# A change to a kernel

A Trainium2 kernel in Tile. Each change is traced through the code before it is run; then its result is given, and at the end why.

## The inputs

From the reference program:

~~~python
D_MODEL = 1024
BATCH = 1
SEQ = 512
DEPTH = 2
DEC_BATCH = 1
DEC_SEQ = 32
PAST_LEN = 512
CHUNK = 64
D_CONV = 1024
CONV_W = 3
N_HEADS = 16
QK_NOPE = 64
QK_ROPE = 32
V_HEAD = 64
Q_LORA = 384
KV_LORA = 256
D_FF = 2816
ROPE_THETA = 10000.0
EPS = 1e-6
Q_BLOCK = 128
ATTN_SCALE = (QK_NOPE + QK_ROPE) ** -0.5
NEG_INF = -1e30
D_IN = 3 * D_CONV + Q_LORA + KV_LORA + QK_ROPE + 2 * D_MODEL
kernel_name = "hybrid_shortconv_mla_stream_step"
_drawn_inputs = setup_inputs
def setup_inputs(seed: int = 0) -> dict:
    key = jax.random.key(seed)
    ks = jax.random.split(key, 24)
    f32 = jnp.float32
    def nrm(k, shape, scale):
        return jax.random.normal(k, shape, f32) * scale
    def gain(k, n):
        return 1.0 + 0.05 * jax.random.normal(k, (DEPTH, n), f32)
    return {
        "x_prompt": nrm(ks[0], (BATCH, SEQ, D_MODEL), 1.0),
        "x_sample": nrm(ks[1], (DEC_BATCH, DEC_SEQ, D_MODEL), 1.0),
        "state_conv": nrm(ks[2], (DEPTH, DEC_BATCH, CONV_W - 1, D_CONV), 1.0),
        "cache_ckv": nrm(ks[3], (DEPTH, DEC_BATCH, PAST_LEN, KV_LORA), 1.0),
        "cache_krope": nrm(ks[4], (DEPTH, DEC_BATCH, PAST_LEN, QK_ROPE), 1.0),
        "w_in": nrm(ks[5], (DEPTH, D_MODEL, D_IN), D_MODEL ** -0.5),
        "norm_attn_pre": gain(ks[6], D_MODEL),
        "norm_attn_post": gain(ks[7], D_MODEL),
        "norm_q": gain(ks[8], Q_LORA),
        "norm_kv": gain(ks[9], KV_LORA),
        "w_uq": nrm(ks[10], (DEPTH, Q_LORA, N_HEADS * (QK_NOPE + QK_ROPE)), Q_LORA ** -0.5),
        "w_ukv": nrm(ks[11], (DEPTH, KV_LORA, N_HEADS * (QK_NOPE + V_HEAD)), KV_LORA ** -0.5),
        "conv_w": nrm(ks[12], (DEPTH, CONV_W, D_CONV), CONV_W ** -0.5),
        "w_conv_out": nrm(ks[13], (DEPTH, D_CONV, D_MODEL), D_CONV ** -0.5),
        "w_attn_out": nrm(ks[14], (DEPTH, N_HEADS * V_HEAD, D_MODEL), (N_HEADS * V_HEAD) ** -0.5),
        "w_merge": nrm(ks[15], (DEPTH, D_MODEL, D_MODEL), D_MODEL ** -0.5),
        "norm_ffn_pre": gain(ks[16], D_MODEL),
        "norm_ffn_post": gain(ks[17], D_MODEL),
        "w_gate_up": nrm(ks[18], (DEPTH, D_MODEL, 2 * D_FF), D_MODEL ** -0.5),
        "w_down": nrm(ks[19], (DEPTH, D_FF, D_MODEL), D_FF ** -0.5),
    }
def setup_inputs(seed=0):
    import zlib
    import numpy as np
    out = dict(_drawn_inputs(seed))
    spreads = {}
    factors = {'norm_q': 7.212}
    for name, (base, spread) in spreads.items():
        noise = np.random.default_rng([zlib.crc32(name.encode()), seed]).standard_normal(out[name].shape)
        drawn = base * np.exp(spread * noise) if base else spread * noise
        out[name] = __import__('jax').numpy.asarray(drawn.astype(out[name].dtype))
    for name, factor in factors.items():
        out[name] = (out[name] * factor).astype(out[name].dtype)
    return out
~~~

## The kernel

This version passes the check below.

~~~python
from contextlib import ExitStack
import concourse.bass as bass
import concourse.tile as tile
from concourse import mybir
from concourse._compat import with_exitstack
F32 = mybir.dt.float32
F32R = mybir.dt.float32r
I32 = mybir.dt.int32
AF = mybir.ActivationFunctionType
ALU = mybir.AluOpType
AX = mybir.AxisListType
P = 128
NL = 2
T = 544
TH = 272
NP = 512
NS = 32
PB = NP - TH
NC = 8
FFC = 22
EPS = 1e-6
QSCALE2 = 96.0
GO = {"attn_pre": 0, "attn_post": 8, "ffn_pre": 16, "ffn_post": 24, "q": 32, "kv": 35, "conv": 37}
NG = 61
TB3 = (0, 128, 144)
SHUF = [(i + 16) % 32 for i in range(32)]
@with_exitstack
def kernel_body(
    ctx: ExitStack,
    tc: tile.TileContext,
    x0: bass.AP,
    hist: bass.AP,
    gains: bass.AP,
    rope: bass.AP,
    ident_d: bass.AP,
    mask_d: bass.AP,
    ckv_n: bass.AP,
    ckv_t: bass.AP,
    krope_t: bass.AP,
    w_in: bass.AP,
    w_a: bass.AP,
    w_b: bass.AP,
    w_mix: bass.AP,
    w_gu: bass.AP,
    w_dn: bass.AP,
    w_ukt: bass.AP,
    w_uv: bass.AP,
    y_out: bass.AP,
    conv_out: bass.AP,
    ckv_out: bass.AP,
    kr_out: bass.AP,
):
    nc = tc.nc
    pe, dve, act, pool = nc.tensor, nc.vector, nc.scalar, nc.gpsimd
    const = ctx.enter_context(tc.tile_pool(name="const", bufs=1))
    rawp = ctx.enter_context(tc.tile_pool(name="rawp", bufs=1))
    wp = ctx.enter_context(tc.tile_pool(name="wp", bufs=1))
    bp = ctx.enter_context(tc.tile_pool(name="bp", bufs=17))
    tp = ctx.enter_context(tc.tile_pool(name="tp", bufs=6))
    sp = ctx.enter_context(tc.tile_pool(name="sp", bufs=6))
    psp = ctx.enter_context(tc.tile_pool(name="psp", bufs=1, space=bass.MemoryType.PSUM))
    dramp = ctx.enter_context(tc.tile_pool(name="dramp", bufs=1, space=bass.MemoryType.DRAM))
    uid = [0]
    def nm(s):
        uid[0] += 1
        return f"{s}_{uid[0]}"
    def blk(shape, dt=F32, s="b"):
        return bp.tile(shape, dt, tag="b", name=nm(s))
    def tmp(shape, dt=F32, s="t"):
        return tp.tile(shape, dt, tag="t", name=nm(s))
    def small(shape, dt=F32, s="s"):
        return sp.tile(shape, dt, tag="s", name=nm(s))
    def tiny(shape, s="y"):
        return sp.tile(shape, F32, tag="y", name=nm(s), bufs=16)
    wide = [False]
    turn = [0]
    cnt = {}
    def ring(key, n):
        cnt[key] = cnt.get(key, -1) + 1
        return f"{key}{cnt[key] % n}"
    def bank(tag):
        t = ring(tag, {"d": 3, "s": 2, "t": 2, "v": 1}[tag])
        return psp.tile([P, 512], F32, tag=t, name=nm("ps_" + t))
    def psd(n=512):
        tag = "d"
        if wide[0]:
            tag = "dstdstd"[turn[0] % 7]
            turn[0] += 1
        return bank(tag)[:, :n]
    def f32(ap):
        return ap.bitcast(F32)
    ident = const.tile([P, P], F32, name="ident")
    ones = const.tile([P, P], F32, name="ones")
    cosT = const.tile([P, T], F32, name="cosT")
    sinT = const.tile([P, T], F32, name="sinT")
    gn = const.tile([P, NL, NG], F32, name="gn")
    histt = const.tile([P, NL, NC, 2], F32, name="histt")
    nc.gpsimd.dma_start(ident, ident_d)
    nc.gpsimd.dma_start(gn, gains)
    dve.memset(ones, 1.0)
    x_mid = [dramp.tile([2, P, NC, TH], F32, name=f"x_mid{l}") for l in range(NL)]
    x_end = dramp.tile([2, P, NC, TH], F32, name="x_end")
    def g(l, key, c):
        return gn[:, l, GO[key] + c : GO[key] + c + 1]
    def split(hi, lo, src, eng_hi=None):
        act.copy(hi, src)
        dve.tensor_sub(lo, src, f32(hi))
    def prep(src, width, big=False):
        raw = rawp.tile([P, 1024], F32, tag=ring("raw", 2), name=nm("raw"))
        nc.sync.dma_start(raw[:, :width], src)
        w = blk([P, 2, 1024], F32R, "w") if big else wp.tile([P, 2, 1024], F32R, tag=ring("w", 3), name=nm("w"))
        split(w[:, 0, :width], w[:, 1, :width], raw[:, :width])
        return w
    def mm3(ps, whi, wlo, xhi, xlo, first, last):
        pe.matmul(ps, lhsT=wlo, rhs=xhi, start=first, stop=False)
        pe.matmul(ps, lhsT=whi, rhs=xlo, start=False, stop=False)
        pe.matmul(ps, lhsT=whi, rhs=xhi, start=False, stop=last)
    def dense(ps, w, rhs, nk, off=0, k0=0, first=True, last=True):
        for k in range(nk):
            o = off + k * P
            mm3(ps, w[:, 0, o : o + P], w[:, 1, o : o + P], rhs[0][:, k0 + k, :], rhs[1][:, k0 + k, :],
                first and k == 0, last and k == nk - 1)
    class Acc:
        def __init__(self):
            self.t = None
            self.q = []
        def square(self, src):
            sq = small([P, TH], s="sq")
            act.activation(sq, src, AF.Square)
            self.q.append(sq)
        def merge(self):
            sq = self.q.pop(0)
            if self.t is None:
                self.t = sq
            else:
                n = small([P, TH], s="acc")
                dve.tensor_add(n, self.t, sq)
                self.t = n
        def add(self, src):
            self.square(src)
            self.merge()
    def rsqrt_cols(accs):
        n = 3 * len(accs)
        ps = psd(n)
        v = tiny([P, 12], "v")[:, :n]
        for i, (acc, scale, eps) in enumerate(accs):
            for b, o in enumerate(TB3):
                pe.matmul(ps[:, 3 * i + b : 3 * i + b + 1], lhsT=acc.t[:, o : o + P], rhs=ones[:, 0:1], start=True, stop=True)
        for i, (acc, scale, eps) in enumerate(accs):
            dve.tensor_scalar(v[:, 3 * i : 3 * i + 3], ps[:, 3 * i : 3 * i + 3], scale, eps, op0=ALU.mult, op1=ALU.add)
        y = tiny([P, 12], "y")[:, :n]
        t = tiny([P, 12], "t")[:, :n]
        dve.tensor_scalar(y.bitcast(I32), v.bitcast(I32), -0.5, float(0x5F3759DF), op0=ALU.mult, op1=ALU.add)
        for _ in range(3):
            dve.tensor_mul(t, y, y)
            dve.scalar_tensor_tensor(t, t, -0.5, v, op0=ALU.mult, op1=ALU.mult)
            dve.scalar_tensor_tensor(y, t, 1.5, y, op0=ALU.add, op1=ALU.mult)
        out = []
        for i in range(len(accs)):
            d = small([P, TH], s="dg")
            for b, (o, a) in enumerate(((0, 0), (P, 0), (2 * P, 112))):
                dve.tensor_scalar_mul(d[:, o : min(o + P, TH)], ident[:, a:P], y[:, 3 * i + b : 3 * i + b + 1])
            out.append(d)
        return out
    def bcast(d, tag="v"):
        ps = bank(tag)[:, :TH]
        for o in (0, P, 2 * P):
            e = min(o + P, TH)
            pe.matmul(ps[:, o:e], lhsT=ones, rhs=d[:, o:e], start=True, stop=True)
        return ps
    FS = 1.0 / (NC * P)
    def stages(n, *fs):
        for t in range(n + len(fs) - 1):
            for d, f in enumerate(fs):
                if 0 <= t - d < n:
                    f(t - d)
    def norm_split(l, key, src, r, dst):
        hi = blk([P, NC, TH], F32R, "hh")
        lo = blk([P, NC, TH], F32R, "hl")
        t = {}
        def scale(c):
            t[c] = small([P, TH], s="hf")
            dve.scalar_tensor_tensor(t[c], src[:, c, :], g(l, key, c), r, op0=ALU.mult, op1=ALU.mult)
            act.copy(hi[:, c, :], t[c])
        def low(c):
            dve.tensor_sub(lo[:, c, :], t[c], f32(hi[:, c, :]))
        stages(NC, scale, low)
        dst.append((hi, lo))
    def post_chain(l, post_key, pre_l, pre_key, m, acc, xb, x_dst, dst):
        d = rsqrt_cols([(acc, FS, EPS)])[0]
        yield
        yield
        r = bcast(d)
        acc2 = Acc()
        ys = {}
        def scale(c):
            ys[c] = small([P, TH], s="y_")
            dve.scalar_tensor_tensor(ys[c], m[:, c, :], g(l, post_key, c), r, op0=ALU.mult, op1=ALU.mult)
        def resid(c):
            dve.tensor_add(xb[:, c, :], ys[c], xb[:, c, :])
            if pre_key is None and c % 2:
                nc.sync.dma_start(x_dst[:, c - 1 : c + 1, :], xb[:, c - 1 : c + 1, :])
            if pre_key is not None:
                acc2.square(xb[:, c, :])
        stages(NC, scale, resid, *([lambda c: acc2.merge()] if pre_key is not None else []))
        if pre_key is None:
            return
        nc.gpsimd.dma_start(x_dst, xb)
        for _ in range(3):
            yield
        d = rsqrt_cols([(acc2, FS, EPS)])[0]
        yield
        yield
        r = bcast(d)
        norm_split(pre_l, pre_key, xb, r, dst)
    chains = []
    def step():
        for ch in list(chains):
            if next(ch, 0) == 0:
                chains.remove(ch)
    def drain():
        while chains:
            step()
    def rope_apply(xr):
        sh = tmp([P, T], s="sh")
        dve.stream_shuffle(sh, xr, SHUF)
        dve.tensor_mul(sh, sh, sinT)
        dve.tensor_mul(xr, xr, cosT)
        dve.tensor_add(xr, xr, sh)
    h = []
    wide[0] = True
    for hf in range(2):
        xb = blk([P, NC, TH], F32, "x0")
        acc = Acc()
        for q in range(4):
            (nc.sync, nc.scalar)[q % 2].dma_start(xb[:, 2 * q : 2 * q + 2, :], x0[hf][:, 2 * q : 2 * q + 2, :])
        for c in range(NC):
            acc.add(xb[:, c, :])
        d = rsqrt_cols([(acc, FS, EPS)])[0]
        norm_split(0, "attn_pre", xb, bcast(d), h)
    nc.gpsimd.dma_start(cosT, rope[0])
    nc.gpsimd.dma_start(sinT, rope[1])
    nc.gpsimd.dma_start(histt, hist)
    for l in range(NL):
        wide[0] = True
        def win_tiles(ms, run=1, big=False):
            ms = list(ms)
            for a in range(0, len(ms), run):
                ws = {}
                for hf in range(2):
                    for m in ms[a : a + run]:
                        if m not in ws:
                            ws[m] = prep(w_in[l, m], 1024, big)
                        if hf >= len(h):
                            drain()
                        ps = psd(TH)
                        dense(ps, ws[m], h[hf], NC)
                        yield m, hf, ps
        lat = [blk([P, 5, TH], F32, "lat") for _ in range(2)]
        kr = tmp([P, T], s="kr")
        accq = [Acc(), Acc()]
        acck = [Acc(), Acc()]
        for m, hf, ps in win_tiles(range(6), 6, True):
            if m < 5:
                act.copy(lat[hf][:, m, :], ps)
                (accq if m < 3 else acck)[hf].add(ps)
            else:
                act.copy(kr[:, hf * TH : (hf + 1) * TH], ps)
            step()
        wide[0] = False
        slot = [blk([P, 4, NP], F32R, f"slot{i}") for i in range(2)]
        mrow = (96, 32)
        for i in range(2):
            nc.gpsimd.dma_start(slot[i][mrow[i] : mrow[i] + 32, :, :], mask_d.bitcast(F32R))
        kra = blk([P, 2, 1056], F32R, "kra")
        krs = kra[:, :, 0:T]
        qbd = kra[:, :, T : T + NP].rearrange("p x (r c) -> p x r c", r=4)
        pool.memset(f32(qbd), 0.0)
        qsn = const.tile([P, 8, 64], F32, tag="qsn", name=nm("qsn"))
        pool.memset(qsn, 0.0)
        krc = tmp([P, NP], s="krc")
        nc.gpsimd.dma_start(krc, krope_t[l])
        z = [blk([P, NC, TH], F32, "z") for _ in range(2)]
        ncv = const.tile([P, NC, 4], F32, name=f"ncv{l}")
        def conv_units():
            for i in range(NC):
                ue = tmp([P, NP + NS + 4], s="ue")
                pool.memset(ue[:, 0:2], 0.0)
                pool.tensor_copy(ue[:, NP + 2 : NP + 4], histt[:, l, i, :])
                cs = {}
                for m, hf, ps in win_tiles([6 + 3 * i]):
                    cs[hf] = small([P, TH], s="cs")
                    act.copy(cs[hf], ps)
                    yield
                for m, hf, ps in win_tiles([7 + 3 * i]):
                    if hf == 0:
                        dve.tensor_mul(ue[:, 2 : 2 + TH], cs[0], ps)
                    else:
                        dve.tensor_mul(ue[:, 2 + TH : 2 + NP], cs[1][:, :PB], ps[:, :PB])
                        dve.tensor_mul(ue[:, NP + 4 :], cs[1][:, PB:], ps[:, PB:])
                        pool.tensor_copy(ncv[:, i, 0:2], ue[:, NP : NP + 2])
                        pool.tensor_copy(ncv[:, i, 2:4], ue[:, NP + 2 + NS : NP + 4 + NS])
                        L = NP + NS + 2
                        cv = tmp([P, L], s="cv")
                        act.mul(cv, ue[:, 0:L], g(l, "conv", 3 * i))
                        for j in (1, 2):
                            dve.scalar_tensor_tensor(cv, ue[:, j : j + L], g(l, "conv", 3 * i + j), cv, op0=ALU.mult, op1=ALU.add)
                    yield
                for m, hf, ps in win_tiles([8 + 3 * i]):
                    if hf == 0:
                        dve.tensor_mul(z[0][:, i, :], cv[:, :TH], ps)
                    else:
                        dve.tensor_mul(z[1][:, i, :PB], cv[:, TH:NP], ps[:, :PB])
                        dve.tensor_mul(z[1][:, i, PB:], cv[:, NP + 2 :], ps[:, PB:])
                    yield
        tg = [None, None]
        def gate_units():
            for hf in range(2):
                tg[hf] = blk([P, NC, TH], F32, "tg")
            for m in range(NC):
                wg = prep(w_in[l, 30 + m], 1024)
                for hf in range(2):
                    ps = psd(TH)
                    dense(ps, wg, h[hf], NC)
                    act.copy(tg[hf][:, m, :], ps)
                    yield
        def chain_units():
            yield from conv_units()
            yield from gate_units()
        du = chain_units()
        def fill(n=1):
            for _ in range(n):
                next(du, None)
        fill()
        dk0, dk1, dq0, dq1 = rsqrt_cols([(acck[0], 1.0 / 256, EPS), (acck[1], 1.0 / 256, EPS),
                                         (accq[0], QSCALE2 / 384, EPS * QSCALE2), (accq[1], QSCALE2 / 384, EPS * QSCALE2)])
        fill(2)
        qn = []
        cf = blk([P, 2, T], F32, "cf")
        c = blk([P, 2, 2, T], F32R, "c")
        for hf in range(2):
            r = bcast((dk0, dk1)[hf], "s")
            hs = slice(hf * TH, (hf + 1) * TH)
            for k in range(2):
                dve.scalar_tensor_tensor(cf[:, k, hs], lat[hf][:, 3 + k, :], g(l, "kv", k), r, op0=ALU.mult, op1=ALU.mult)
            split(c[:, 0, :, hs], c[:, 1, :, hs], cf[:, :, hs])
        for hf in range(2):
            r = bcast((dq0, dq1)[hf], "t")
            q_ = blk([P, 2, 3, TH], F32R, "qn")
            for k in range(3):
                t = small([P, TH], s="qf")
                dve.scalar_tensor_tensor(t, lat[hf][:, k, :], g(l, "q", k), r, op0=ALU.mult, op1=ALU.mult)
                split(q_[:, 0, k, :], q_[:, 1, k, :], t)
            qn.append((q_[:, 0], q_[:, 1]))
        nc.gpsimd.dma_start(ckv_out[l], cf)
        rope_apply(kr)
        nc.gpsimd.dma_start(kr_out[l], kr[0:32, :])
        for i in range(2):
            b0 = 64 if i == 0 else 0
            split(slot[i][b0 : b0 + 32, 2, :], slot[i][b0 : b0 + 32, 3, :], kr[b0 : b0 + 32, :NP])
        split(krs[:, 0, :NP], krs[:, 1, :NP], krc)
        split(krs[:, 0, NP:], krs[:, 1, NP:], kr[:, NP:])
        fill(2)
        cns = const.tile([NS, 2, 256], F32R, tag="cns", name=nm("cns"))
        pt = bank("t")
        for k in range(2):
            pe.transpose(pt[:NS, k * P : (k + 1) * P], cf[:, k, NP:T], ident)
        split(cns[:, 0], cns[:, 1], pt[:NS, :256])
        pth = blk([P, 4, 512], F32R, "pth")
        ptl = blk([P, 4, 512], F32R, "ptl")
        for t in (pth, ptl):
            for b in (0, 2):
                pool.memset(f32(t[:, b, 0:P]), 0.0)
        rh, rl = pth[:, 3, :], ptl[:, 3, :]
        at = [blk([P, NC, TH], F32, "at") for _ in range(2)]
        TB = {(0, 1): (0, 0), (0, 0): (0, 256), (1, 0): (1, 0), (1, 1): (1, 256), (1, 2): (2, 256), (1, 3): (2, 0)}
        vs = {}
        def attn_group(r):
            wa = prep(w_a[l, r, :, 0:384], 384)
            xr = tmp([P, T], s="xr")
            for hf in range(2):
                ps = psd(TH)
                dense(ps, wa, qn[hf], 3)
                act.copy(xr[:, hf * TH : (hf + 1) * TH], ps)
            rope_apply(xr)
            split(rh, rl, xr[:, :NP])
            for i in range(4):
                s = slice(32 * i, 32 * i + 32)
                split(qbd[s, 0, r, s], qbd[s, 1, r, s], xr[s, NP:])
        def attn_v(r):
            wa = prep(w_a[l, r, :, 384:896], 512)
            v = blk([P, 2, 4, 256], F32R, "v")
            for t2 in range(2):
                ps = psd(512)
                for t in range(2):
                    tt = 2 * t2 + t
                    for k in range(2):
                        o = k * 256
                        mm3(ps[:, t * 256 : t * 256 + 256], c[:, 0, k, tt * P : tt * P + P], c[:, 1, k, tt * P : tt * P + P],
                            wa[:, 0, o : o + 256], wa[:, 1, o : o + 256], k == 0, k == 1)
                pr = ps.rearrange("p (t n) -> p t n", t=2)
                split(v[:, 0, 2 * t2 : 2 * t2 + 2, :], v[:, 1, 2 * t2 : 2 * t2 + 2, :], pr)
            vs[r] = v
        def attn_prep(j):
            wb = prep(w_b[l, j], 640)
            ps = psd(512)
            for k in range(2):
                o = 384 + k * P
                mm3(ps, wb[:, 0, o : o + P], wb[:, 1, o : o + P], c[:, 0, k, :NP], c[:, 1, k, :NP], k == 0, k == 1)
            for i in range(2):
                s = slice(64 * i, 64 * i + 64)
                split(slot[i][s, 2, :], slot[i][s, 3, :], ps[s, :])
                hq = 32 * ((2 * j + i) % 4)
                b0 = 64 if i == 0 else 0
                nc.gpsimd.dma_start(slot[i][b0 : b0 + 32, 0, :], rh[hq : hq + 32, :])
                nc.gpsimd.dma_start(slot[i][b0 : b0 + 32, 1, :], rl[hq : hq + 32, :])
            for hf in range(2):
                ps = psd(TH)
                dense(ps, wb, qn[hf], 3)
                n = TH if hf == 0 else PB
                for i in range(2):
                    s = slice(64 * i, 64 * i + 64)
                    split(slot[i][s, 0, hf * TH : hf * TH + n], slot[i][s, 1, hf * TH : hf * TH + n], ps[s, :n])
                    if hf == 1:
                        act.copy(qsn[s, j, 32 * i : 32 * i + 32], ps[s, PB:])
        probs = {}
        last_exp = [None]
        def attn_s(k, qt):
            sl = slot[k % 2]
            n = (256, 256, 384, 512)[qt]
            nk = (qt + 1) * P
            ps = bank("s")
            q = slice(qt * P, qt * P + P)
            mm3(ps[:, :n], sl[:, 0, q], sl[:, 1, q], sl[:, 2, :n], sl[:, 3, :n], True, True)
            mx = tiny([P, 1])
            dve.tensor_reduce(mx, ps[:, :nk], axis=AX.X, op=ALU.max, negate=True)
            pr = tmp([P, NP], s="pr")
            sm = tiny([P, 1])
            act.activation(pr[:, :nk], ps[:, :nk], AF.Exp, bias=mx, accum_out=sm)
            rs = tiny([P, 1])
            dve.reciprocal(rs, sm)
            dve.tensor_scalar_mul(pr[:, :nk], pr[:, :nk], rs)
            probs[qt] = pr
        TP = (((1, 1, 1), (2, 0, 0), (3, 1, 0)),
              ((0, 2, 0), (1, 3, 0), (2, 2, 1), (3, 3, 1)),
              ((1, 3, 3), (2, 2, 2), (3, 3, 2)))
        def attn_t(b):
            pt = bank("t")
            for o, qt, kt in TP[b]:
                pe.transpose(pt[:, o * P : o * P + P], probs[qt][:, kt * P : kt * P + P], ident)
            o = 0 if b == 1 else P
            split(pth[:, b, o:], ptl[:, b, o:], pt[:, o:])
        def attn_pv(k):
            j, i = k // 2, k % 2
            v = vs[j // 2]
            pv = bank("v")
            jj = (j % 2) * P
            for qp in range(2):
                nkt = 2 + 2 * qp
                for kt in range(nkt):
                    b, o = TB[(qp, kt)]
                    mm3(pv[:, qp * 256 : qp * 256 + 256], v[:, 0, kt, jj : jj + P], v[:, 1, kt, jj : jj + P],
                        pth[:, b, o : o + 256], ptl[:, b, o : o + 256], kt == 0, kt == nkt - 1)
            s = slice(64 * i, 64 * i + 64)
            act.copy(at[0][s, j, :], pv[s, :TH])
            act.copy(at[1][s, j, :PB], pv[s, TH:])
        attn_group(0)
        fill()
        attn_v(0)
        attn_prep(0)
        fill(2)
        for k in range(16):
            attn_s(k, 0)
            attn_s(k, 1)
            fill()
            attn_s(k, 2)
            attn_s(k, 3)
            attn_t(0)
            if k % 4 == 2 and k < 14:
                attn_group(k // 4 + 1)
            fill()
            attn_t(1)
            attn_t(2)
            if k % 2 == 1 and k < 15:
                attn_prep(k // 2 + 1)
            fill()
            attn_pv(k)
            if k % 4 == 3 and k < 15:
                attn_v(k // 4 + 1)
        nc.gpsimd.dma_start(conv_out[l], ncv)
        ct = blk([P, 2, 2, T], F32R, "ct")
        cn = blk([P, 2, 4, 256], F32R, "cn")
        for src, dst in ((ckv_t, ct[:, :, :, :NP]), (ckv_n, cn)):
            raw = rawp.tile([P, 1024], F32, tag=ring("raw", 2), name=nm("raw"))
            nc.sync.dma_start(raw, src[l])
            rr = raw.rearrange("p (a b) -> p a b", a=2 if src is ckv_t else 4)
            split(dst[:, 0], dst[:, 1], rr)
        act.copy(ct[:, :, :, NP:], f32(c[:, :, :, NP:]))
        qcs, prs, ptss = {}, {}, {}
        def smp_q(hh):
            uk = rawp.tile([P, 4, 256], F32, tag=ring("raw", 2), name=nm("uk"))
            nc.sync.dma_start(uk, w_ukt[l, hh])
            qc = blk([P, 2, 2, 256], F32R, "qc")
            for m in range(2):
                ps = psd(256)
                for j in range(4):
                    pe.matmul(ps[:, j * 64 : j * 64 + 64], lhsT=uk[:, j, m * P : m * P + P],
                              rhs=qsn[:, 4 * hh + j, :], start=True, stop=True)
                split(qc[:, 0, m, :], qc[:, 1, m, :], ps)
            qcs[hh] = qc
        def smp_s(hh, gi):
            qc = qcs[hh]
            gg = slice(gi * P, gi * P + P)
            pr = tmp([P, T], s="prs")
            mxs, pss, sms = [], [], []
            for n0 in (0, TH):
                ps = bank("s")[:, :TH]
                ns = slice(n0, n0 + TH)
                for k in range(2):
                    mm3(ps, qc[:, 0, k, gg], qc[:, 1, k, gg], ct[:, 0, k, ns], ct[:, 1, k, ns], k == 0, False)
                mm3(ps, qbd[:, 0, 2 * hh + gi], qbd[:, 1, 2 * hh + gi], krs[:, 0, ns], krs[:, 1, ns], False, True)
                mx = tiny([P, 1])
                dve.tensor_reduce(mx, ps, axis=AX.X, op=ALU.max, negate=True)
                mxs.append(mx)
                pss.append(ps)
            mx = tiny([P, 1])
            dve.tensor_tensor(mx, mxs[0], mxs[1], op=ALU.min)
            for i, n0 in enumerate((0, TH)):
                sm = tiny([P, 1])
                last_exp[0] = act.activation(pr[:, n0 : n0 + TH], pss[i], AF.Exp, bias=mx, accum_out=sm)
                sms.append(sm)
            sm = tiny([P, 1])
            dve.tensor_add(sm, sms[0], sms[1])
            rs = tiny([P, 1])
            dve.reciprocal(rs, sm)
            dve.tensor_scalar_mul(pr, pr, rs)
            prs[gi] = pr
        def smp_t(hh, gi):
            gg = slice(gi * P, gi * P + P)
            if gi == 0:
                ptss[hh] = (blk([P, 2, 4, 256], F32R, "pts"), tmp([NS, 2, 256], F32R, s="pte"))
            pts, pte = ptss[hh]
            pr = prs[gi]
            pt = bank("t")
            for kt in range(4):
                pe.transpose(pt[:, kt * P : kt * P + P], pr[:, kt * P : kt * P + P], ident)
            p4 = pt.rearrange("p (k n) -> p k n", k=4)
            split(pts[:, 0, :, gg], pts[:, 1, :, gg], p4)
            pt = bank("t")
            pe.transpose(pt[:NS, :P], pr[:, NP:], ident)
            split(pte[:, 0, gg], pte[:, 1, gg], pt[:NS, :P])
        cxs = {}
        def smp_c(hh):
            pts, pte = ptss[hh]
            cx = tmp([P, 2, 256], s="cx")
            for m in range(2):
                ps = psd(256)
                mo = slice(m * P, m * P + P)
                for kt in range(4):
                    mm3(ps, cn[:, 0, kt, mo], cn[:, 1, kt, mo], pts[:, 0, kt, :], pts[:, 1, kt, :], kt == 0, False)
                mm3(ps, cns[:, 0, mo], cns[:, 1, mo], pte[:, 0, :], pte[:, 1, :], False, True)
                act.copy(cx[:, m, :], ps)
            cxs[hh] = cx
        def smp_v(hh):
            uv = rawp.tile([P, 2, 512], F32, tag=ring("raw", 2), name=nm("uv"))
            nc.sync.dma_start(uv, w_uv[l, hh])
            ps = psd(256)
            for j in range(4):
                for m in range(2):
                    pe.matmul(ps[:, j * 64 : j * 64 + 64], lhsT=uv[:, m, j * P : j * P + P],
                              rhs=cxs[hh][:, m, j * 64 : j * 64 + 64], start=m == 0, stop=m == 1)
            p4 = ps.rearrange("p (j i q) -> p j i q", j=4, i=2)
            for i in range(2):
                s = slice(64 * i, 64 * i + 64)
                act.copy(at[1][s, 4 * hh : 4 * hh + 4, PB:], p4[s, :, i, :])
        def expand(src, dst):
            for hf in range(2):
                hi = blk([P, NC, TH], F32R, "xh")
                lo = blk([P, NC, TH], F32R, "xl")
                for q in range(4):
                    s = slice(2 * q, 2 * q + 2)
                    split(hi[:, s, :], lo[:, s, :], src[hf][:, s, :])
                dst.append((hi, lo))
        zz, aa = [], []
        smp_q(0)
        fill()
        smp_s(0, 0)
        smp_q(1)
        fill()
        smp_s(0, 1)
        fill()
        smp_t(0, 0)
        smp_s(1, 0)
        fill()
        smp_t(0, 1)
        smp_s(1, 1)
        fill()
        smp_c(0)
        smp_t(1, 0)
        fill()
        smp_t(1, 1)
        smp_v(0)
        fill()
        smp_c(1)
        fill()
        smp_v(1)
        expand(z, zz)
        fill(100)
        expand(at, aa)
        wide[0] = True
        for hf in range(2):
            for q in range(4):
                s = slice(2 * q, 2 * q + 2)
                act.activation(tg[hf][:, s, :], tg[hf][:, s, :], AF.Sigmoid)
        for m in range(NC):
            wo = prep(w_mix[l, m], 1024)
            for hf in range(2):
                ps = psd(TH)
                dense(ps, wo, zz[hf], NC)
                dve.tensor_mul(tg[hf][:, m, :], tg[hf][:, m, :], ps)
        mxb = [(blk([P, NC, TH], F32R, "mh"), blk([P, NC, TH], F32R, "ml")) for _ in range(2)]
        for m in range(NC):
            wg = prep(w_in[l, 38 + m], 1024)
            sg = [None, None]
            for hf in range(2):
                ps = psd(TH)
                dense(ps, wg, h[hf], NC)
                sg[hf] = small([P, TH], s="sg")
                act.activation(sg[hf], ps, AF.Sigmoid)
            wo = prep(w_mix[l, 8 + m], 1024)
            for hf in range(2):
                ps = psd(TH)
                dense(ps, wo, aa[hf], NC)
                dve.tensor_mul(sg[hf], sg[hf], ps)
                dve.tensor_add(sg[hf], sg[hf], tg[hf][:, m, :])
                split(mxb[hf][0][:, m, :], mxb[hf][1][:, m, :], sg[hf])
        def tail(units, nk_pieces, big, rhs, l, post_key, pre_l, pre_key, x_src, x_dst):
            out = []
            mres = [blk([P, NC, TH], F32, "m") for _ in range(2)]
            accs = [Acc(), Acc()]
            ws = {}
            for m, hf in units:
                if m not in ws:
                    ws[m] = [prep(src(m), w, (m, i) in big) for i, (src, w) in enumerate(nk_pieces)]
                ps = psd(TH)
                for pi, (src, wdt) in enumerate(nk_pieces):
                    dense(ps, ws[m][pi], rhs(hf, pi), wdt // P, first=pi == 0, last=pi == len(nk_pieces) - 1)
                    step()
                act.copy(mres[hf][:, m, :], ps)
                accs[hf].add(ps)
                if m == NC - 1:
                    xb = blk([P, NC, TH], F32, "xb")
                    nc.gpsimd.dma_start(xb, x_src(hf))
                    chains.append(post_chain(l, post_key, pre_l, pre_key, mres[hf], accs[hf], xb, x_dst(hf), out))
            return out
        xs = x0 if l == 0 else x_end
        units = [(m, hf) for hf in range(2) for m in range(8)]
        h2 = tail(units, [(lambda m: w_mix[l, 16 + m], 1024)], {(m, 0) for m in range(8)}, lambda hf, pi: mxb[hf], l,
                  "attn_post", l, "ffn_pre", lambda hf: xs[hf], lambda hf: x_mid[l][hf])
        ff = [[(blk([P, n, TH], F32R, "fh"), blk([P, n, TH], F32R, "fl")) for n in (8, 8, 6)] for _ in range(2)]
        wg = {}
        GR = 4
        def gu(i, hf):
            for u in range(2):
                if (i, u) not in wg:
                    wg[(i, u)] = prep(w_gu[l, 2 * i + u], 1024, 3 <= 2 * i + u < 2 * GR)
            if hf >= len(h2):
                drain()
            ps = psd(TH)
            dense(ps, wg[(i, 0)], h2[hf], NC)
            sl = small([P, TH], s="sl")
            act.activation(sl, ps, AF.Silu)
            step()
            ps = psd(TH)
            dense(ps, wg[(i, 1)], h2[hf], NC)
            dve.tensor_mul(sl, sl, ps)
            fh, fl = ff[hf][i // 8]
            split(fh[:, i % 8, :], fl[:, i % 8, :], sl)
            step()
        for i, hf in [(i, hf) for hf in range(2) for i in range(GR)] + [(i, hf) for i in range(GR, FFC) for hf in range(2)]:
            gu(i, hf)
        pieces = [(lambda m: w_dn[l, m, :, 0:1024], 1024), (lambda m: w_dn[l, m, :, 1024:2048], 1024),
                  (lambda m: w_dn[l, m, :, 2048:2816], 768)]
        units = [(m, hf) for m in range(6) for hf in range(2)] + [(6, 0), (7, 0), (6, 1), (7, 1)]
        last = l == NL - 1
        h = tail(units, pieces, {(6, i) for i in range(3)}, lambda hf, pi: ff[hf][pi], l, "ffn_post", l + 1,
                 None if last else "attn_pre", lambda hf: x_mid[l][hf], lambda hf: y_out[hf] if last else x_end[hf])
        if last:
            drain()
def _layout(inputs):
    import numpy as np
    d = {k: np.asarray(v) for k, v in inputs.items()}
    def tiles(w, mt):
        k, n = w.shape
        return np.ascontiguousarray(w.reshape(k // P, P, n // mt, mt).transpose(2, 1, 0, 3)).reshape(n // mt, P, -1)
    def halves(x):
        return np.ascontiguousarray(x.reshape(2, TH, NC, P).transpose(0, 3, 2, 1))
    a = {}
    a["x0"] = halves(np.concatenate([d["x_prompt"][0], d["x_sample"][0]], axis=0))
    a["hist"] = np.ascontiguousarray(d["state_conv"][:, 0].reshape(NL, 2, NC, P).transpose(3, 0, 2, 1))
    gl = []
    for k in ("norm_attn_pre", "norm_attn_post", "norm_ffn_pre", "norm_ffn_post", "norm_q", "norm_kv"):
        gl.append(d[k].reshape(NL, -1, P).transpose(2, 0, 1))
    gl.append(d["conv_w"].reshape(NL, 3, NC, P).transpose(3, 0, 2, 1).reshape(P, NL, 24))
    a["gains"] = np.ascontiguousarray(np.concatenate(gl, axis=2))
    pos = np.arange(T, dtype=np.float32)
    inv = np.power(np.float32(10000.0), -np.arange(16, dtype=np.float32) / np.float32(16))
    ang = (inv[:, None] * pos[None, :]).astype(np.float32)
    cos, sin = np.cos(ang), np.sin(ang)
    a["rope"] = np.stack([np.tile(np.concatenate([cos, cos]), (4, 1)), np.tile(np.concatenate([-sin, sin]), (4, 1))]).astype(np.float32)
    a["ident"] = np.eye(P, dtype=np.float32)
    mask = np.zeros((32, 4, NP), np.float32)
    ch = np.arange(NP) // 64
    for kc in range(8):
        mask[kc, 0] = np.where(ch < kc, -(2.0**100), 0.0)
        mask[kc, 2] = ch == kc
    a["mask"] = mask
    ck = d["cache_ckv"][:, 0]
    a["ckv_n"] = np.ascontiguousarray(ck.reshape(NL, 4, P, 256).transpose(0, 2, 1, 3)).reshape(NL, P, 1024)
    a["ckv_t"] = np.ascontiguousarray(ck.reshape(NL, NP, 2, P).transpose(0, 3, 2, 1)).reshape(NL, P, 1024)
    a["krope_t"] = np.ascontiguousarray(np.tile(d["cache_krope"][:, 0].transpose(0, 2, 1), (1, 4, 1)))
    win, wa, wb, wmix, wgu, wdn, wukt, wuv = ([] for _ in range(8))
    for l in range(NL):
        w = d["w_in"][l]
        cols = [w[:, 3072:3712], np.tile(w[:, 3712:3744], (1, 4))]
        for i in range(NC):
            cols += [w[:, o + i * P : o + i * P + P] for o in (1024, 2048, 0)]
        cols += [w[:, 3744:4768], w[:, 4768:5792]]
        win.append(tiles(np.concatenate(cols, axis=1), P))
        uq = d["w_uq"][l].reshape(384, 16, 96)
        ukv = d["w_ukv"][l].reshape(256, 16, 128)
        qr = tiles(uq[:, :, 64:].reshape(384, 512), P)
        qnp = tiles(uq[:, :, :64].reshape(384, 1024), P)
        kn = np.ascontiguousarray(ukv[:, :, :64])
        vv = np.ascontiguousarray(ukv[:, :, 64:]).reshape(256, 1024)
        wa.append(np.concatenate([qr, tiles(vv, 256)], axis=2))
        wb.append(np.concatenate([qnp, tiles(kn.reshape(256, 1024), P)], axis=2))
        wmix.append(np.concatenate([tiles(d[k][l], P) for k in ("w_conv_out", "w_attn_out", "w_merge")], axis=0))
        gu = tiles(d["w_gate_up"][l], P)
        wgu.append(np.stack([gu[:FFC], gu[FFC:]], axis=1).reshape(2 * FFC, P, 1024))
        wdn.append(tiles(d["w_down"][l], P))
        wukt.append(kn.reshape(256, 2, 4, P).transpose(1, 3, 2, 0).reshape(2, P, 4, 256))
        wuv.append(vv.reshape(2, P, 2, 512).transpose(2, 1, 0, 3))
    for k, v in (("w_in", win), ("w_a", wa), ("w_b", wb), ("w_mix", wmix), ("w_gu", wgu), ("w_dn", wdn), ("w_ukt", wukt), ("w_uv", wuv)):
        a[k] = np.ascontiguousarray(np.stack(v))
    return a
_OUTS = [("y_out", (2, P, NC, TH)), ("conv_out", (NL, P, NC, 4)), ("ckv_out", (NL, P, 2, T)), ("kr_out", (NL, 32, T))]
def kernel(**inputs):
    import numpy as np
    import concourse.bacc as bacc
    from concourse.bass_utils import run_bass_kernel_spmd
    nc = bacc.Bacc("TRN2", target_bir_lowering=False, num_devices=1)
    a = _layout(inputs)
    arrays, args = {}, []
    for name, v in a.items():
        arrays[f"in_{name}"] = v
        args.append(nc.dram_tensor(f"in_{name}", v.shape, F32, kind="ExternalInput").ap())
    for name, shape in _OUTS:
        args.append(nc.dram_tensor(f"out_{name}", shape, F32, kind="ExternalOutput").ap())
    with tile.TileContext(nc) as tc:
        kernel_body(tc, *args)
    r = run_bass_kernel_spmd(nc, [arrays], core_ids=[0]).results[0]
    y = r["out_y_out"].transpose(0, 3, 2, 1).reshape(T, NC * P)
    cv = r["out_conv_out"].transpose(0, 3, 2, 1).reshape(NL, 4, NC * P)
    ck = r["out_ckv_out"].transpose(0, 3, 2, 1).reshape(NL, T, 256)
    kr = r["out_kr_out"].transpose(0, 2, 1)
    def o(v):
        return np.ascontiguousarray(v)
    return (o(y[None, :NP]), o(y[None, NP:]), o(cv[:, None, :2]), o(ck[:, None, :NP]), o(kr[:, None, :NP]),
            o(cv[:, None, 2:]), o(ck[:, None, NP:]), o(kr[:, None, NP:]))
~~~

## The check

Each version is built for the chip and then run in the instruction-level simulator with its race detector on. The run must end, and the outputs must be finite and agree with the reference within bounds. A version can fail by a data race, a semaphore race, a deadlock, NaN or inf, wrong values, a read of memory that it has not written, or a refusal by the build. The simulator fills memory that was never written with NaN and refuses most reads of bytes that still belong to an earlier tile. Tile gives a tile its slot at its first write; tiles of one tag take their slots in the order in which the code first writes them, while other ready work may be reordered; a deadlock over slots is found when the kernel is built.

## Change 1, to the kernel above

~~~diff
--- before.py
+++ after.py
@@ -174,45 +174,84 @@
             for d, f in enumerate(fs):
                 if 0 <= t - d < n:
                     f(t - d)
+    NW = NC // 2
+    def pair(t, c):
+        return t[:, 2 * c : 2 * c + 2, :]
+    def wide_r(r):
+        return r.unsqueeze(1).to_broadcast([P, 2, TH])
+    class Acc2:
+        def __init__(self):
+            self.q = []
+            self.w = None
+            self.t = None
+        def square(self, src):
+            sq = tmp([P, 2, TH], s="sqw")
+            act.activation(sq, src, AF.Square)
+            self.q.append(sq)
+        def merge(self):
+            sq = self.q.pop(0)
+            if self.w is None:
+                self.w = sq
+            else:
+                dve.tensor_add(self.w, self.w, sq)
+        def fold(self):
+            self.t = small([P, TH], s="acc")
+            dve.tensor_add(self.t, self.w[:, 0, :], self.w[:, 1, :])
     def norm_split(l, key, src, r, dst):
         hi = blk([P, NC, TH], F32R, "hh")
         lo = blk([P, NC, TH], F32R, "hl")
         t = {}
         def scale(c):
-            t[c] = small([P, TH], s="hf")
-            dve.scalar_tensor_tensor(t[c], src[:, c, :], g(l, key, c), r, op0=ALU.mult, op1=ALU.mult)
-            act.copy(hi[:, c, :], t[c])
+            t[c] = tmp([P, 2, TH], s="hf")
+            dve.tensor_mul(t[c], pair(src, c), wide_r(r))
+            for e in range(2):
+                act.mul(hi[:, 2 * c + e, :], t[c][:, e, :], g(l, key, 2 * c + e))
         def low(c):
-            dve.tensor_sub(lo[:, c, :], t[c], f32(hi[:, c, :]))
-        stages(NC, scale, low)
+            for e in range(2):
+                cc = 2 * c + e
+                dve.scalar_tensor_tensor(lo[:, cc, :], t[c][:, e, :], g(l, key, cc), f32(hi[:, cc, :]),
+                                         op0=ALU.mult, op1=ALU.subtract)
+        stages(NW, scale, low)
         dst.append((hi, lo))
-    def post_chain(l, post_key, pre_l, pre_key, m, acc, xb, x_dst, dst):
+    def post_chain(pre_l, pre_key, m, acc, xb, x_dst, dst):
         d = rsqrt_cols([(acc, FS, EPS)])[0]
         yield
         yield
         r = bcast(d)
-        acc2 = Acc()
-        ys = {}
+        acc2 = Acc2()
         def scale(c):
-            ys[c] = small([P, TH], s="y_")
-            dve.scalar_tensor_tensor(ys[c], m[:, c, :], g(l, post_key, c), r, op0=ALU.mult, op1=ALU.mult)
+            dve.tensor_mul(pair(m, c), pair(m, c), wide_r(r))
         def resid(c):
-            dve.tensor_add(xb[:, c, :], ys[c], xb[:, c, :])
-            if pre_key is None and c % 2:
-                nc.sync.dma_start(x_dst[:, c - 1 : c + 1, :], xb[:, c - 1 : c + 1, :])
-            if pre_key is not None:
-                acc2.square(xb[:, c, :])
-        stages(NC, scale, resid, *([lambda c: acc2.merge()] if pre_key is not None else []))
+            dve.tensor_add(pair(xb, c), pair(m, c), pair(xb, c))
+            if pre_key is None:
+                nc.sync.dma_start(pair(x_dst, c), pair(xb, c))
+            else:
+                acc2.square(pair(xb, c))
+        stages(NW, scale, resid, *([lambda c: acc2.merge()] if pre_key is not None else []))
         if pre_key is None:
             return
+        acc2.fold()
         nc.gpsimd.dma_start(x_dst, xb)
         for _ in range(3):
             yield
         d = rsqrt_cols([(acc2, FS, EPS)])[0]
         yield
         yield
-        r = bcast(d)
-        norm_split(pre_l, pre_key, xb, r, dst)
+        norm_split(pre_l, pre_key, xb, bcast(d), dst)
+    def first_chain(xb, src, dst, delay):
+        acc = Acc2()
+        for q in range(NW):
+            (nc.sync, nc.scalar)[q % 2].dma_start(pair(xb, q), pair(src, q))
+        for q in range(NW):
+            acc.square(pair(xb, q))
+            acc.merge()
+        acc.fold()
+        for _ in range(delay):
+            yield
+        d = rsqrt_cols([(acc, FS, EPS)])[0]
+        for _ in range(delay):
+            yield
+        norm_split(0, "attn_pre", xb, bcast(d), dst)
     chains = []
     def step():
         for ch in list(chains):
@@ -230,14 +269,8 @@
     h = []
     wide[0] = True
     for hf in range(2):
-        xb = blk([P, NC, TH], F32, "x0")
-        acc = Acc()
-        for q in range(4):
-            (nc.sync, nc.scalar)[q % 2].dma_start(xb[:, 2 * q : 2 * q + 2, :], x0[hf][:, 2 * q : 2 * q + 2, :])
-        for c in range(NC):
-            acc.add(xb[:, c, :])
-        d = rsqrt_cols([(acc, FS, EPS)])[0]
-        norm_split(0, "attn_pre", xb, bcast(d), h)
+        chains.append(first_chain(blk([P, NC, TH], F32, "x0"), x0[hf], h, 2 * hf))
+        step()
     nc.gpsimd.dma_start(cosT, rope[0])
     nc.gpsimd.dma_start(sinT, rope[1])
     nc.gpsimd.dma_start(histt, hist)
@@ -256,12 +289,25 @@
                         ps = psd(TH)
                         dense(ps, ws[m], h[hf], NC)
                         yield m, hf, ps
+        def gate_u(ue, cs, hf, ps):
+            if hf == 0:
+                dve.tensor_mul(ue[:, 2 : 2 + TH], cs[0], ps)
+            else:
+                dve.tensor_mul(ue[:, 2 + TH : 2 + NP], cs[1][:, :PB], ps[:, :PB])
+                dve.tensor_mul(ue[:, NP + 4 :], cs[1][:, PB:], ps[:, PB:])
         lat = [blk([P, 5, TH], F32, "lat") for _ in range(2)]
         kr = tmp([P, T], s="kr")
         accq = [Acc(), Acc()]
         acck = [Acc(), Acc()]
-        for m, hf, ps in win_tiles(range(6), 6, True):
-            if m < 5:
+        first = [{}, {}]
+        ue0 = tmp([P, NP + NS + 4], s="ue")
+        for m, hf, ps in win_tiles(range(8), 8, True):
+            if m == 6:
+                first[0][hf] = small([P, TH], s="cs")
+                act.copy(first[0][hf], ps)
+            elif m == 7:
+                gate_u(ue0, first[0], hf, ps)
+            elif m < 5:
                 act.copy(lat[hf][:, m, :], ps)
                 (accq if m < 3 else acck)[hf].add(ps)
             else:
@@ -284,27 +330,27 @@
         ncv = const.tile([P, NC, 4], F32, name=f"ncv{l}")
         def conv_units():
             for i in range(NC):
-                ue = tmp([P, NP + NS + 4], s="ue")
+                ue = ue0 if i == 0 else tmp([P, NP + NS + 4], s="ue")
                 pool.memset(ue[:, 0:2], 0.0)
                 pool.tensor_copy(ue[:, NP + 2 : NP + 4], histt[:, l, i, :])
-                cs = {}
-                for m, hf, ps in win_tiles([6 + 3 * i]):
-                    cs[hf] = small([P, TH], s="cs")
-                    act.copy(cs[hf], ps)
-                    yield
-                for m, hf, ps in win_tiles([7 + 3 * i]):
-                    if hf == 0:
-                        dve.tensor_mul(ue[:, 2 : 2 + TH], cs[0], ps)
-                    else:
-                        dve.tensor_mul(ue[:, 2 + TH : 2 + NP], cs[1][:, :PB], ps[:, :PB])
-                        dve.tensor_mul(ue[:, NP + 4 :], cs[1][:, PB:], ps[:, PB:])
-                        pool.tensor_copy(ncv[:, i, 0:2], ue[:, NP : NP + 2])
-                        pool.tensor_copy(ncv[:, i, 2:4], ue[:, NP + 2 + NS : NP + 4 + NS])
-                        L = NP + NS + 2
-                        cv = tmp([P, L], s="cv")
-                        act.mul(cv, ue[:, 0:L], g(l, "conv", 3 * i))
-                        for j in (1, 2):
-                            dve.scalar_tensor_tensor(cv, ue[:, j : j + L], g(l, "conv", 3 * i + j), cv, op0=ALU.mult, op1=ALU.add)
+                if i > 0:
+                    cs = {}
+                    for m, hf, ps in win_tiles([6 + 3 * i]):
+                        cs[hf] = small([P, TH], s="cs")
+                        act.copy(cs[hf], ps)
+                        yield
+                    for m, hf, ps in win_tiles([7 + 3 * i]):
+                        gate_u(ue, cs, hf, ps)
+                        if hf == 0:
+                            yield
+                pool.tensor_copy(ncv[:, i, 0:2], ue[:, NP : NP + 2])
+                pool.tensor_copy(ncv[:, i, 2:4], ue[:, NP + 2 + NS : NP + 4 + NS])
+                L = NP + NS + 2
+                cv = tmp([P, L], s="cv")
+                act.mul(cv, ue[:, 0:L], g(l, "conv", 3 * i))
+                for j in (1, 2):
+                    dve.scalar_tensor_tensor(cv, ue[:, j : j + L], g(l, "conv", 3 * i + j), cv, op0=ALU.mult, op1=ALU.add)
+                if i > 0:
                     yield
                 for m, hf, ps in win_tiles([8 + 3 * i]):
                     if hf == 0:
@@ -639,19 +685,23 @@
             mres = [blk([P, NC, TH], F32, "m") for _ in range(2)]
             accs = [Acc(), Acc()]
             ws = {}
+            left = [NC, NC]
             for m, hf in units:
+                left[hf] -= 1
                 if m not in ws:
                     ws[m] = [prep(src(m), w, (m, i) in big) for i, (src, w) in enumerate(nk_pieces)]
                 ps = psd(TH)
                 for pi, (src, wdt) in enumerate(nk_pieces):
                     dense(ps, ws[m][pi], rhs(hf, pi), wdt // P, first=pi == 0, last=pi == len(nk_pieces) - 1)
                     step()
-                act.copy(mres[hf][:, m, :], ps)
+                if (m, hf) == (5, 0) and len(nk_pieces) > 1:
+                    del ws[m]
+                act.mul(mres[hf][:, m, :], ps, g(l, post_key, m))
                 accs[hf].add(ps)
-                if m == NC - 1:
+                if left[hf] == 0:
                     xb = blk([P, NC, TH], F32, "xb")
                     nc.gpsimd.dma_start(xb, x_src(hf))
-                    chains.append(post_chain(l, post_key, pre_l, pre_key, mres[hf], accs[hf], xb, x_dst(hf), out))
+                    chains.append(post_chain(pre_l, pre_key, mres[hf], accs[hf], xb, x_dst(hf), out))
             return out
         xs = x0 if l == 0 else x_end
         units = [(m, hf) for hf in range(2) for m in range(8)]
@@ -681,7 +731,7 @@
             gu(i, hf)
         pieces = [(lambda m: w_dn[l, m, :, 0:1024], 1024), (lambda m: w_dn[l, m, :, 1024:2048], 1024),
                   (lambda m: w_dn[l, m, :, 2048:2816], 768)]
-        units = [(m, hf) for m in range(6) for hf in range(2)] + [(6, 0), (7, 0), (6, 1), (7, 1)]
+        units = [(m, hf) for m in range(5) for hf in range(2)] + [(5, 0), (6, 0), (7, 0), (6, 1), (7, 1), (5, 1)]
         last = l == NL - 1
         h = tail(units, pieces, {(6, i) for i in range(3)}, lambda hf, pi: ff[hf][pi], l, "ffn_post", l + 1,
                  None if last else "attn_pre", lambda hf: x_mid[l][hf], lambda hf: y_out[hf] if last else x_end[hf])
~~~

### Trace

**1. The diff, hunk by hunk.**
- `Acc2`, `pair`, `wide_r` are new. Squares move from tag `s` to tag `t` as `[P, 2, TH]`, and `fold` makes one `s` tile.
- `norm_split`: temps move to tag `t`, 4 double chunks. The gain goes through `act.mul`, and the low part is `(t*g) - hi`.
- `post_chain`: works in place in `m`. The gain moves out to `tail`.
- `first_chain`: the prologue becomes a generator, with delay 0 for half 0 and 2 for half 1.
- First loop: `win_tiles(range(8), 8, True)`, so 8 big weights of tag `b`. `ue0` (tag `t`) and `first` (tag `s`) are new.
- `conv_units`: unit 0 skips tiles 6 and 7, so its yields change. The convolution comes after the loop.
- `tail`: `left`, `del ws[m]`, `act.mul` with the post gain.
- FFN-down unit order: five pairs, then (5,0),(6,0),(7,0),(6,1),(7,1),(5,1).

**2. Values of the norm hunks.** `t = src*r`, `hi = t*g`, `lo = t*g - hi`: the same split up to rounding. In the tail, `accs[hf].add(ps)` squares the raw `ps`, while `mres` holds `ps*g`. Multiplying later by `r` gives `ps*g*r`, as before. `wide_r(r)` repeats one PSUM row twice; the other input is in SBUF, so VectorE has a single PSUM tensor input. `act.mul(..., g(...))` uses a `[P, 1]` scale, already used for `cv`. Nothing goes wrong here.

**3. `first_chain` and its steps.** Half 0 has delay 0, runs to its end in one `step()`, and appends to `h`. Half 1 stops at its first yield. Step after m=0: second yield. After m=1: rsqrt and a yield. After m=2: a yield. After m=3: `norm_split`. `h` has two entries before hf=1 starts. For l=1 the last `post_chain` needs 8 resumes (yields at 2+3+2, then the end), and m=0..7 supplies 8.

**4. Tag `s`, 6 slots, in the first loop.** Does the extra `cs` overflow it? In half 0 `first[0][0]` is written at m=6 and last read by `gate_u` at m=7. In half 1 at m=4 the live tiles are accq0, acck0, accq1, the old acck1, `sq` and `n`: six. The half-0 `cs` is already gone. At m=6 the four sums plus `cs` make five. It fits.

**5. Tag `t`, 6 slots.** For l=1, `norm_split` after m=7 finds `kr` and `ue0` live and adds two or three. `post_chain` holds `w` and two squares before `kr` is written. Then come `kr`, `krc`, `ue0`, `cv`, and later `sh`. It fits. `ue0` columns 0:2 and 514:516 are written by `pool.memset` and `pool.tensor_copy` before `act.mul(cv, ue[:, 0:L], ...)`, and `gate_u` fills the rest.

**6. Tag `b`, 17 slots, in the first loop.** For l=1 half 0: hh0, hl0, mres1, xb1, lat0 and 8 weights are 13. With hh1, hl1 and lat1 it is 16. The `ff` tiles are released by the last down unit. In the down tail, ff 12, mres 2 and w6 3 make 17. `xb0` is written after (7,0), the last reader of `ff[0]`, so six slots open. The `del` after (5,0) makes (5,1) prepare tile 5 again through `wp`. This holds.

**7. Where does the changed yield count move the gate tiles?** Yields of `conv_units` before: 6 × 8 = 48. After: i=0 gives only the two of `win_tiles([8 + 3 * i])`. For i=1..7 there are two for `cs`, one at `hf == 0`, one after `cv` and two for `z`, so 6 × 7 = 42. The sum is 44.

Fills before the k loop: `fill()` 1, `fill(2)` 3, `fill(2)` 5, `fill()` 6, `fill(2)` 8. Each k adds three, so k=0..11 ends at 44. Call 45, the first fill of k=12, enters `gate_units` and issues `act.copy(tg[0][:, 0, :], ps)`, the first write of `tg[0]`. Previously that was call 49, the second fill of k=13.

**8. Is there a `b` slot for `tg[0]` at k=12?** Live tiles:
- hh and hl of both halves: 4, read by the gates themselves and later ones;
- `slot[0]`, `slot[1]`: 2, read until k=15;
- `kra`: 1, read by `smp_s`;
- `z`: 2, read by `expand(z, zz)`;
- `c`: 1, read by `attn_prep(7)` and `ct`;
- `qn`: 2, last read in `attn_prep(7)`;
- `pth`, `ptl`: 2; `at`: 2;
- `v` for r=3: 1, written after `attn_pv(11)` in the slot of r=2.

The total is 17. `lat`, `cf` and the big weights are gone. `tg[0]` is the eighteenth, and the first tile that can leave is `qn[0]`, whose last reader is `dense(ps, wb, qn[hf], 3)` in `attn_prep(7)` at k=13 (`k % 2 == 1 and k < 15`).

**9. Can `attn_prep(7)` run ahead of the waiting copy?** It allocates no `b` tile, so only PSUM could stop it. `wide[0]` is False, so `psd` rings over d0, d1, d2, one buffer each. Let call 45 take bank x. Call 46 takes x+1 (its copy is the first write of `tg[1]`, behind `tg[0]`). Call 47 takes x+2 (its copy writes `tg[0]`). Call 48 needs x and call 49 needs x+1. The three `psd` calls of `attn_prep(7)` then need x+2, x and x+1.

All three banks hold gate results whose copies wait for `tg` slots. The prep's first bank, x+2, is released only by call 47's copy into `tg[0]`. So `tg[0]` waits for `qn[0]`, `qn[0]` waits for the prep's matmuls, and those wait for banks held for `tg`. The ring closes.

**10. The same test on the earlier placement,** to check the count. Call 49 holds bank x, and the prep takes x+1, x+2, x. The dense on `qn[0]` uses x+2, which is free. That releases `qn[0]`, the copy to `tg[0]` runs, and x frees for the dense on `qn[1]`. Call 50 then takes the slot of `qn[1]`. That order has no cycle, with the same 17 tiles, so the four lost yields make the difference.

**11. Remaining places.** `expand(z, zz)` comes after 64 fills, and conv ends at 44, so `z` is complete. The `ncv` copies follow both `gate_u` halves. The DMA `pair(x_dst, c)` covers the same two chunks as before.

**12. Weighing.** No value, race or operand fault was found. The slot cycle arises in layer 0 with every ordering, because reordering cannot pass the one-buffer banks or the first-write order of tag `b`. Expected: the build reports a deadlock over slots around `tg[0]`.

Verdict before the run: it deadlocks (chance of passing: 5 in 100).

### Result

The version deadlocked.

~~~text
DeadlockException: Deadlock detected!
Tile qsn_1495_11986 (needed by I-11987, InstMemset from kernel.py::326) is waiting for a slot of tag 'qsn' of pool 'const' (bufs=1); all of that tag's slots are held by qsn_94_734.
Tile tg_621_3968 (needed by I-4000, InstTensorCopy from kernel.py::371) is waiting for a slot of tag 'b' of pool 'bp' (bufs=17); all of that tag's slots are held by at_140_1025, at_141_1026, c_117_889, hh_13_134, hh_53_347, hl_14_135, hl_54_348, kra_93_732, pth_138_1019, ptl_139_1020, qn_121_910, qn_126_927, slot0_91_728, slot1_92_729, v_608_3913, z_96_738, z_97_739.
Tile raw_731_4599 (needed by I-4600, InstDMACopy from kernel.py::110) is waiting for a slot of tag 'raw1' of pool 'rawp' (bufs=1); all of that tag's slots are held by raw_688_4367.
Tile w_689_4369 (needed by I-4370, InstTensorCopy from kernel.py::106) is waiting for a slot of tag 'w2' of pool 'wp' (bufs=1); all of that tag's slots are held by w_641_4072.
Tile raw_740_4693 (needed by I-4694, InstDMACopy from kernel.py::541) is waiting for a slot of tag 'raw0' of pool 'rawp' (bufs=1); all of that tag's slots are held by raw_705_4467.
Tile w_706_4469 (needed by I-4470, InstTensorCopy from kernel.py::106) is waiting for a slot of tag 'w0' of pool 'wp' (bufs=1); all of that tag's slots are held by w_667_4204.
Tile ps_d0_654_4146 (needed by I-4147, InstMatmult from kernel.py::115) is waiting for a slot of tag 'd0' of pool 'psp' (bufs=1); all of that tag's slots are held by ps_d0_625_3975.
Tile ps_d1_668_4207 (needed by I-4208, InstMatmult from kernel.py::115) is waiting for a slot of tag 'd1' of pool 'psp' (bufs=1); all of that tag's slots are held by ps_d1_637_4031.
Tile ps_d2_673_4251 (needed by I-4252, InstMatmult from kernel.py::115) is waiting for a slot of tag 'd2' of pool 'psp' (bufs=1); all of that tag's slots are held by ps_d2_642_4075.
If the tiles on a line above must be live at the same time, raise bufs= for their tag or give some of them another tag.
[cut]
~~~

## Trying a fix

Steps 7 to 9 found this fault: `tg_621` is the eighteenth `b` tile; `qn_121` and `qn_126` still hold slots. Gate banks `ps_d0_625`, `ps_d1_637` and `ps_d2_642` block `ps_d0_654`, `ps_d1_668` and likely the prep's `ps_d2_673`. Four units of delay before the gates are needed. The message is cut.

~~~diff
--- before.py
+++ after.py
@@ -373,4 +373,6 @@
         def chain_units():
             yield from conv_units()
+            for _ in range(4):
+                yield
             yield from gate_units()
         du = chain_units()
~~~

Calls 45 to 48 now issue nothing, so call 49, the second fill of k=13, enters `gate_units` with one bank. `attn_prep(7)` then finds the next two banks free, and its dense on `qn[0]` can finish, which frees a slot for `tg[0]`. Calls up to 44 stay as they were, and from 49 on the gates follow the passing placement. The remaining risk is a fault hidden behind the deadlock: layer 1 and the reordered down tail, whose `b` count reaches exactly 17. Chance of passing: 84 in 100.

The patched version passed the check.

The patched version passed, in the simulator and not on a chip. The result confirms that four empty yields are enough, and the patch cures the fault: when `attn_prep(7)` starts, only one bank holds a gate result that waits for `tg`. Fewer yields were not run. It gives up filler work at calls 45 to 48, while the first unit's earlier convolution stays. Counting the names that `nm` numbers in code order, `ps_d1_668` is call 49's bank and `ps_d2_673` is the prep's first bank.

## Why change 1 failed

The deciding rule is the given one: tiles of one tag are first written in code order, so the prep's tile of a single-buffer bank waits for the gate result before it, which keeps the bank until its copy into `tg` has run. At most one such bank may be held when `attn_prep(7)` starts, or its dense on `qn[0]` cannot run. Before the change the 48 yields of `conv_units` kept to that, by count alone.

On a chip. The build stops while the instructions are being ordered, so no program exists and nothing reaches a chip.

The trace in hindsight. The verdict before the run was right. Steps 7 to 9 decided it: the lost yields, the 17 holders and the bank ring.

Step 9 is false in "so only PSUM could stop it": `prep(w_b[l, j], 640)` also needs a `rawp` and a `wp` slot. The `w` ring gives that prep w1, whose earlier tile is done after call 46, so the finding stands.

The patched version restores the start at call 49 and passes, which agrees with step 10. Its pass shows no further fault in the places that steps 2 to 6 and 11 examined.

To carry over. When a change alters the number of yields of a generator that fills gaps in another loop, recount at which trip its next stage first writes a tile. Then check that the readers which must free that tile's slot need no slot, of a bank or of any other tag, that the waiting stage already holds.
